# A change to a kernel

A Trainium2 kernel in raw Bass. Each change is traced through the code before it is run; then its result is given, and at the end why.

## The inputs

From the reference program:

~~~python
D_MODEL = 1024
BATCH = 1
SEQ = 1024
DEPTH = 1
DEC_BATCH = 8
DEC_SEQ = 4
PAST_LEN = 2048
PAGE_SIZE = 128
HEAD_DIM = 64
N_HEADS = 8
N_KV_HEADS = 2
GROUP = N_HEADS // N_KV_HEADS
ATTN_WIDTH = N_HEADS * HEAD_DIM
KV_WIDTH = N_KV_HEADS * HEAD_DIM
CMP_BLOCK = 64
CMP_HIDDEN = 128
SEL_BLOCK = CMP_BLOCK
N_SEL = 16
WINDOW = 512
WIN_QBLOCK = 128
SEL_QBLOCK = 64
ROT_DIM = HEAD_DIM // 4
ROPE_THETA = 500000.0
RNN_WIDTH = D_MODEL - ATTN_WIDTH
RNN_BLOCKS = 8
RNN_BLOCK_W = RNN_WIDTH // RNN_BLOCKS
CONV_W = 4
LRU_C = 8.0
D_FF = ((8 * D_MODEL + 3 * 256 - 1) // (3 * 256)) * 256
IN_COLS = 2 * RNN_WIDTH + ATTN_WIDTH + 6 * KV_WIDTH + 3 * N_HEADS
ATTN_SCALE = HEAD_DIM ** -0.5
EPS = 1e-6
NEG_INF = -1e30
FORCE_SCORE = 1e4
kernel_name = 'hymba_rglru_nsa_adaln_step'
~~~

The reference program's inputs, by name, type and shape:

~~~text
x_prompt: float32 [1, 1024, 1024]
x_sample: float32 [8, 4, 1024]
cache_cmp_kv: float32 [1, 160, 128, 2, 2, 64]
cache_sel_kv: float32 [1, 160, 128, 2, 2, 64]
state_win_kv: float32 [1, 8, 512, 2, 2, 64]
state_conv: float32 [1, 8, 3, 512]
state_lru_h: float32 [1, 8, 512]
page_table: int32 [8, 16]
c_prompt: float32 [1, 1024]
c_sample: float32 [8, 1024]
ln1_g: float32 [1, 1024]
ln2_g: float32 [1, 1024]
w_ada: float32 [1, 1024, 6144]
b_ada: float32 [1, 6144]
w_in: float32 [1, 1024, 2328]
conv_w: float32 [1, 4, 512]
conv_b: float32 [1, 512]
lru_wa: float32 [1, 8, 64, 64]
lru_ba: float32 [1, 512]
lru_wx: float32 [1, 8, 64, 64]
lru_bx: float32 [1, 512]
lru_lambda: float32 [1, 512]
cmp_pe: float32 [1, 2, 64, 64]
cmp_w1: float32 [1, 2, 64, 64, 128]
cmp_w2: float32 [1, 2, 128, 64]
gn_rnn: float32 [1, 512]
gn_attn: float32 [1, 512]
w_out: float32 [1, 1024, 1024]
w_gate: float32 [1, 1024, 2816]
w_up: float32 [1, 1024, 2816]
w_down: float32 [1, 2816, 1024]
final_g: float32 [1024]
~~~

## The kernel

This version passes the check below. Parts that the changes do not touch are left out, as marked.

~~~python
import math
from contextlib import ExitStack
import numpy as np
import concourse.bass as bass
from concourse import mybir
F32 = mybir.dt.float32
I32 = mybir.dt.int32
ALU = mybir.AluOpType
ACT = mybir.ActivationFunctionType
AX = mybir.AxisListType.X
ds = bass.ds
P = 128
D_MODEL = 1024
SEQ = 1024
DEC_BATCH = 8
DEC_SEQ = 4
PAST_LEN = 2048
PAGE_SIZE = 128
N_PAGES = PAST_LEN // PAGE_SIZE
HEAD_DIM = 64
N_HEADS = 8
N_KV = 2
GROUP = N_HEADS // N_KV
ATTN_WIDTH = N_HEADS * HEAD_DIM
KV_WIDTH = N_KV * HEAD_DIM
BLOCK = 64
CMP_HIDDEN = 128
N_SEL = 16
WINDOW = 512
ROT_DIM = HEAD_DIM // 4
HALF = ROT_DIM // 2
ROPE_THETA = 500000.0
RNN_WIDTH = D_MODEL - ATTN_WIDTH
RNN_BLOCK_W = RNN_WIDTH // 8
CONV_W = 4
LRU_C = 8.0
D_FF = ((8 * D_MODEL + 3 * 256 - 1) // (3 * 256)) * 256
SCALE = HEAD_DIM ** -0.5
EPS = 1e-6
NEG = -1e30
KD = D_MODEL // P
RS = DEC_BATCH * DEC_SEQ
ROWS = SEQ + RS
TILES = SEQ // P
NG = 3
GR = ROWS // NG
KR = RNN_WIDTH // P
KA = ATTN_WIDTH // P
KF = D_FF // P
COND = 1 + DEC_BATCH
KV_COLS = 6 * KV_WIDTH
NAT_COLS = KV_COLS + 3 * N_HEADS
Q_COL = 2 * RNN_WIDTH
NAT_COL = Q_COL + ATTN_WIDTH
NBP = SEQ // BLOCK
NBS = PAST_LEN // BLOCK
SG = DEC_BATCH // 4
BT = DEC_BATCH // SG
QR = N_KV * DEC_SEQ * GROUP
TP = PAST_LEN // P
WP = WINDOW // P
L_CHUNK = 8
N_LCH = BLOCK // L_CHUNK
ROWF = L_CHUNK * 2 * KV_WIDTH
NFREE = N_SEL - 3
NCAND = NBS - 2
VEC = {}
# ... lines 68 to 73 left out
N_VEC = _at
class Steps:
    def __init__(self, eng, sem):
        self.eng, self.sem, self.base, self.n = eng, sem, 0, 0
    def done(self, ins):
        ins.then_inc(self.sem, 1)
        self.n += 1
    def fence(self):
        self.eng.wait_ge(self.sem, self.base + self.n)
    def then(self, ins):
        self.done(ins)
        self.fence()
    def enter(self, i, per):
        self.start, self.per = self.base + self.n, per
        self.base, self.n = self.start + i * per, 0
    def leave(self, trips):
        assert self.n == self.per, (self.n, self.per)
        self.base, self.n = self.start + trips * self.per, 0
def bcast(ap, axis, n):
    v = ap.unsqueeze(axis)
    shape = list(v.shape)
    shape[axis] = n
    return v.to_broadcast(shape)
def constants():
# ... lines 98 to 101 left out
    pos = np.concatenate([np.arange(SEQ), np.tile(PAST_LEN + np.arange(DEC_SEQ), DEC_BATCH)]).astype(f)
# ... lines 103 to 141 left out
class Ctx:
    def __init__(self, nc, stack, dram):
        self.nc, self.stack, self.dram, self.made = nc, stack, dram, []
        self.psum = stack.enter_context(nc.psum_tensor("banks", [P, 8 * 512], F32))
        self.ps = [self.psum[:, j * 512:(j + 1) * 512] for j in range(8)]
    def sems(self, names):
        made = [self.nc.alloc_semaphore(name=n) for n in names.split()]
        self.made += made
        return made
    def recycle(self):
        self.nc.clear_and_free_semaphores(self.made)
        self.made = []
        self.nc.all_engine_barrier()
def sb(nc, stack, name, shape, dt=F32):
    return stack.enter_context(nc.sbuf_tensor(name, shape, dt))
WC = 4
LATE_WC = 1
EARLY = 2 * KD
def factor_sums(pe, out, w, cT):
    for c in range(KD):
        m = pe.matmul(out, lhsT=cT[:, c, :], rhs=w[:, c, :], start=(c == 0), stop=(c == KD - 1))
    return m
def turn_factors(pe, bank, at, nat, ident, n):
    for m in range(n):
        r = pe.matmul(bank[:, ds(at * COND + m * COND, COND)], lhsT=nat[:, m * P:(m + 1) * P], rhs=ident[0:COND, 0:COND],
                      start=True, stop=True)
    return r
# ... lines 169 to 192 left out
        def _(sp):
            sp.dma_start(ident[:, :], d["ident"]).then_inc(ident_loaded, 16)
            sp.dma_start(c_nat[0:1, :], d["c_prompt"]).then_inc(cond_loaded, 16)
            sp.dma_start(c_nat[1:COND, :], d["c_sample"]).then_inc(cond_loaded, 16)
            for j in range(2):
                sp.dma_start(x_nat[:, 4 * j:4 * j + 4, :],
                             d["x_prompt"][0, 4 * j * P:(4 * j + 4) * P, :].rearrange("(t p) n -> p t n", p=P)
                             ).then_inc(x_loaded[j], 16)
            sp.dma_start(x_nat[0:RS, TILES, :], d["x_sample"].rearrange("b s n -> (b s) n")).then_inc(x_loaded[2], 16)
            for q in range(EARLY // WC):
                sp.dma_start(w[q], w_view[:, :, q * WC * P:(q + 1) * WC * P]).then_inc(w_loaded[q], 16)
# ... lines 204 to 301 left out
def norm_rows(k, tag, parts, sources, outs, adaln=None):
# ... lines 303 to 307 left out
    NPART = len(parts)
# ... lines 309 to 370 left out
def copy_chunk(dst):
    def take(dve, s, i, p, banks, tmp):
        for g in range(NG):
            r = dve.tensor_copy(dst[:, ds(i * 2 + p, 1), g * GR:(g + 1) * GR], banks[g].unsqueeze(1))
            if g < NG - 1:
                s.done(r)
        return r
    take.per = 2 * (NG - 1)
    return take
def rg_lru(k, z_in, z_gate, vec, state, mods, cT, ident):
    nc, ps, d = k.nc, k.ps, k.dram
    SLOTS = KR
# ... lines 383 to 388 left out
    LATE = 6 * KD - EARLY
    ROUNDS = LATE // LATE_WC // SLOTS
    V = {n: vec[:, a:b] for n, (a, b) in VEC.items()}
    LAST = 3 + 3 * DEC_BATCH + 1 + DEC_BATCH
# ... lines 393 to 402 left out
        last = sb(nc, st, "last", [P, KR, LAST])
# ... lines 404 to 426 left out
        def _(pool):
            pool.memset(wa[:, :, :, :], 0.0).then_inc(cleared, 1)
        @block.tensor
        def _(pe):
            def factors(i, p):
                pe.wait_ge(ada_loaded[p], i * 16 + 16)
                pe.wait_ge(ada_copied, i * SLOTS + p + 1)
                factor_sums(pe, ps[6][p % 2 * 32:p % 2 * 32 + COND, 0:LATE_WC * P], w_ada[p], cT).then_inc(ada_summed, 1)
            def turn(i, p):
                pe.wait_ge(ada_copied, i * SLOTS + p + 3)
                turn_factors(pe, ps[7], i * (SLOTS * LATE_WC) + p * LATE_WC, f_nat[:, p, :], ident, LATE_WC).then_inc(ada_turned, 1)
# ... lines 438 to 468 left out
            def take_factors(count):
                for _ in range(count):
                    n = next(blocks)
                    act.wait_ge(ada_summed, SLOTS + n + 1)
                    act.wait_ge(ada_turned, n + 1)
                    act.activation(f_nat[:, n % SLOTS, :], ps[6][n % 2 * 32:n % 2 * 32 + COND, 0:LATE_WC * P], ACT.Copy
                                   ).then_inc(ada_copied, 1)
# ... lines 476 to 566 left out
def keys_and_values(k, hT, qT, qR, kvn, kT, gates, q_plain, q_rot, k_new, v_new, gate_rows, ident, kv_stored):
# ... lines 568 to 572 left out
    HN = NAT_COLS // 2
    T9 = TILES + 1
    with ExitStack() as st:
# ... lines 576 to 583 left out
        def rows_of(t):
            return min(P, ROWS - t * P)
# ... lines 586 to 672 left out
        def _(dve):
# ... lines 674 to 711 left out
            T = [tmp[:, j, :].rearrange("p (t h n) -> p t h n", h=N_KV, n=HALF) for j in range(4)]
# ... lines 713 to 734 left out
def compress(k, ck_s, cv_s, ck_p, cv_p, ident, page_rows, space):
# ... lines 736 to 744 left out
    NPB = NBP + 1
    counts = [P, P, NPB]
    LP = L_CHUNK // 2
    STEPS = (SG + 1) * LP
    TRIPS = N_LCH // 2
    AHEAD = STEPS + 1
# ... lines 751 to 765 left out
        def turn_of(v):
            return v // LP, v % LP
        def source(v, p):
            g, l = turn_of(v)
            n = counts[g]
            buf = (rows[g][p] if g < SG else prows[p][:, :])[0:n, :].rearrange("p (l c n) -> p l c n", c=2, n=KV_WIDTH)
            return buf[:, 2 * l:2 * l + 2], n
        def sums(g, c):
            n = 2 * counts[g]
            return ps[c][:, g * n:(g + 1) * n] if g < SG else ps[2][:, c * n:(c + 1) * n]
# ... lines 776 to 793 left out
        def _(pool):
            pool.memset(zero[:, :], 0.0).then_inc(zero_set, 1)
            pool.memset(w2k[:, :, :], 0.0).then_inc(w2_clear, 1)
            for n in range(N_LCH):
                p = n % 2
                if n >= 2:
                    pool.wait_ge(multiplied, (n - 1) * STEPS + AHEAD)
                for g in range(SG):
                    pool.indirect_dma_start(rows[g][p], None, cmp_rows,
                                            bass.IndirectOffsetOnAxis(ap=page_rows[:, g, n:n + 1], axis=0)
                                            ).then_inc(rows_loaded[g][p], 16)
# ... lines 805 to 864 left out
        def copy_turn(eng, copy, copied, e, i, p, v):
            at = p * STEPS + v
            n = counts[turn_of(v)[0]]
            eng.wait_ge(turned, i * (2 * STEPS) + at + 1)
            eng.wait_ge(multiplied, i * (2 * STEPS) + at - 1 + AHEAD)
            for h in range(N_KV):
                copy(zt[at % 2][e * HEAD_DIM:(e + 1) * HEAD_DIM, :, h * n:(h + 1) * n],
                     ps[4 + 2 * (at % 2) + e][h * HEAD_DIM:(h + 1) * HEAD_DIM, 0:2 * n].rearrange("p (c n) -> p c n", c=2)
                     ).then_inc(copied, 1)
        @block.scalar
        def _(act):
            with act.Fori(0, TRIPS) as i:
                for p in range(2):
                    for v in range(STEPS):
                        copy_turn(act, lambda o, x: act.activation(o, x, ACT.Copy), copied_a, 1, i, p, v)
            act.wait_ge(bias_ready, 1)
            for c in range(2):
                for g in range(SG + 1):
                    dst = hid[:, c, g, :] if g < SG else hid_p[:, c, :]
                    act.activation(dst, sums(g, c), ACT.Gelu_apprx_tanh, bias=bias[:, c:c + 1]
                                   ).then_inc(hid_ready, 1)
# ... lines 886 to 904 left out
def prompt_attention(k, qT, qR, kvn, kT, gates, ck_p, cv_p, attn, ident):
# ... lines 906 to 911 left out
    WT = WINDOW // P
    units = [(t, h, br) for t in range(TILES) for h in range(N_KV) for br in (1, 2)]
    tiles_of = [list(range(t + 1)) if br == 1 else list(range(max(0, t - WT), t + 1)) for t, h, br in units]
    U = len(units)
# ... lines 916 to 918 left out
    HT = TILES // 2
    with ExitStack() as st:
# ... lines 921 to 923 left out
        Q = [sb(nc, st, f"q_rot{h}", [P, SEQ]) for h in range(N_KV)]
        QC = [sb(nc, st, f"q_plain{h}", [P, SEQ]) for h in range(N_KV)]
# ... lines 926 to 937 left out
        def _(sp):
            sp.dma_start(diag[:, :], d["mask_diag"]).then_inc(masks_loaded, 16)
            sp.dma_start(tail[:, :], d["mask_tail"]).then_inc(masks_loaded, 16)
            sp.dma_start(cmask[:, :, :].rearrange("p t n -> p (t n)"), d["mask_cmp"]).then_inc(masks_loaded, 16)
            sp.wait_ge(v_clear, 1)
            for j in range(HT * N_KV):
                sp.dma_start(vx[j * NBP:(j + 1) * NBP, j, :], cv_p[:, (j % N_KV) * HEAD_DIM:(j % N_KV + 1) * HEAD_DIM]
                             ).then_inc(v_spread, 16)
        @block.gpsimd
        def _(pool):
            pool.memset(vx[:, :, :], 0.0).then_inc(v_clear, 1)
# ... lines 949 to 1022 left out
                        turn(u - 2)
                    if u >= 3:
                        pv(u - 3)
        @block.scalar
        def _(act):
            with act.Fori(0, KA) as i:
                def exp(u):
                    act.wait_ge(max_ready, i * U + u + 1)
                    if u >= 2:
                        act.wait_ge(turned0, i * U + u - 1)
                        if second[u - 2]:
                            act.wait_ge(turned1, i * C1 + upto[u - 2])
                    n = len(tiles_of[u]) * P
                    if u >= 4:
                        act.wait_ge(merged, i * U + u - 3)
                    act.activation(probs[u % 2][:, 0:n], psum[:, (u % 2) * 1024:(u % 2) * 1024 + n], ACT.Exp,
                                   bias=nmax[:, u % 4:u % 4 + 1], accum_out=den[:, u % 4:u % 4 + 1]).then_inc(probs_ready, 1)
                def copy(u):
                    act.wait_ge(turned0, i * U + u + 1)
                    if u >= 2:
                        act.wait_ge(out_summed, i * U + u - 1)
                    n = min(len(tiles_of[u]), 4) * P
                    act.activation(pT[u % 2][:, 0:n], ps[4][:, 0:n], ACT.Copy).then_inc(copied0, 1)
                act.wait_ge(cmp_shifted, i + 1)
                act.activation(cs[:, :, :, :], cs[:, :, :, :], ACT.Exp).then_inc(cmp_exp, 1)
                for u in range(U + 2):
                    if u < U:
                        exp(u)
                    if u >= 2:
                        copy(u - 2)
        @block.vector
        def _(dve):
            s = Steps(dve, stepped)
            for h in range(N_KV):
                other = slice((1 - h) * HEAD_DIM, (2 - h) * HEAD_DIM)
                s.done(dve.memset(Q[h][other, :], 0.0))
                s.done(dve.memset(QC[h][other, :], 0.0))
            s.fence()
            dve.wait_ge(masks_loaded, 48)
            for dst, src in ((diag_b, diag), (tail_b, tail), (ident_b, ident)):
                dve.tensor_copy(dst[:, :], src[:, :]).then_inc(masks_cast, 1)
            per = 2 + 7 + 2 * U
            with dve.Fori(0, KA) as i:
                s.enter(i, per)
                def top(u):
                    dve.wait_ge(scored, i * U + u + 1)
                    if u >= 4:
                        dve.wait_ge(probs_ready, i * U + u - 3)
                    n = len(tiles_of[u]) * P
                    dve.tensor_reduce(nmax[:, u % 4:u % 4 + 1], psum[:, (u % 2) * 1024:(u % 2) * 1024 + n], AX, ALU.max,
                                      negate=True).then_inc(max_ready, 1)
                def copy(u):
                    if second[u]:
                        dve.wait_ge(turned1, i * C1 + upto[u])
                        if u >= 2:
                            dve.wait_ge(out_summed, i * U + u - 1)
                        n = len(tiles_of[u]) * P
                        dve.tensor_copy(pT[u % 2][:, 512:n], ps[5][:, 0:n - 512]).then_inc(copied1, 1)
                def merge(u):
                    t, h, br = units[u]
                    j = slice(u % 4, u % 4 + 1)
                    dve.wait_ge(probs_ready, i * U + u + 1)
                    s.then(dve.reciprocal(coef[:, j], den[:, j]))
                    s.then(dve.tensor_tensor(coef[:, j], coef[:, j], gsel[:, t, br, h:h + 1], ALU.mult))
                    dve.wait_ge(out_summed, i * U + u + 1)
                    out = attn[:, t, ds(i * HEAD_DIM + h * GROUP * HEAD_DIM, HEAD_DIM)]
                    if u:
                        dve.wait_ge(merged, i * U + u)
                    dve.scalar_tensor_tensor(out, ps[6 + u % 2][:, 0:HEAD_DIM], coef[:, j], out, ALU.mult, ALU.add
                                             ).then_inc(merged, 1)
                for h in range(N_KV):
                    part = slice(h * HEAD_DIM, (h + 1) * HEAD_DIM)
                    for dst, src in ((Q, qR), (QC, qT)):
                        dve.tensor_scalar(dst[h][part, :], src[part, ds(i, 1), 0:SEQ].rearrange("p a n -> p (a n)"), SCALE,
                                          None, ALU.mult).then_inc(staged, 1)
                for h in range(N_KV):
                    s.done(dve.tensor_copy(gsel[:, :, :, h], gates[:, 0:TILES, :].rearrange("p t (b h) -> p t b h", b=3)[
                        :, :, :, ds(i + h * GROUP, 1)].rearrange("p t b h -> p t (b h)")))
                dve.wait_ge(cmp_scored, i + 1)
                scores = ps[6][:, 0:TILES * N_KV * NBP].rearrange("p (t h n) -> p t h n", h=N_KV, n=NBP)
                s.then(dve.tensor_tensor(cs[:, :, :, :], scores, bcast(cmask[:, :, :], 2, N_KV), ALU.add))
                s.then(dve.tensor_reduce(cst[:, 0, :, :], cs[:, :, :, :], AX, ALU.max))
                s.then(dve.tensor_scalar(cst[:, 0, :, :], cst[:, 0, :, :], -1e29, None, ALU.max))
                dve.tensor_tensor(cs[:, :, :, :], cs[:, :, :, :], bcast(cst[:, 0, :, :], 3, NBP), ALU.subtract
                                  ).then_inc(cmp_shifted, 1)
                dve.wait_ge(cmp_exp, i + 1)
                s.then(dve.tensor_reduce(cst[:, 1, :, :], cs[:, :, :, :], AX, ALU.add))
                s.then(dve.tensor_scalar(cst[:, 1, :, :], cst[:, 1, :, :], 1e-30, None, ALU.max))
                s.then(dve.reciprocal(cst[:, 1, :, :], cst[:, 1, :, :]))
                s.then(dve.tensor_tensor(cst[:, 1, :, :], cst[:, 1, :, :], gsel[:, :, 0, :], ALU.mult))
                dve.tensor_tensor(cs[:, :, :, :], cs[:, :, :, :], bcast(cst[:, 1, :, :], 3, NBP), ALU.mult
                                  ).then_inc(cmp_probs, 1)
                top(0)
                top(1)
                dve.wait_ge(cmp_turned, i + 1)
                dve.tensor_copy(cT[:, :, :], ps[7][:, 0:2 * P].rearrange("p (a n) -> p a n", a=2)).then_inc(cmp_copied, 1)
                for j in range(2):
                    dve.wait_ge(cmp_summed, i * 2 + j + 1)
                    for h in range(N_KV):
                        r = dve.tensor_copy(attn[:, j * HT:(j + 1) * HT, ds(i * HEAD_DIM + h * GROUP * HEAD_DIM, HEAD_DIM)],
                                            ps[6 + j][:, :].rearrange("p (t h n) -> p t h n", h=N_KV, n=HEAD_DIM)[:, :, h, :])
                        r.then_inc(cmp_merged if h else merged_half, 1)
                dve.wait_ge(cmp_merged, i * 2 + 2)
                dve.wait_ge(merged_half, i * 2 + 2)
                for u in range(2, U + 3):
                    if u < U:
                        top(u)
                    if u < U + 2:
                        copy(u - 2)
                    if u >= 3:
                        merge(u - 3)
                s.leave(KA)
            dve.wait_ge(merged, KA * U)
def sample_attention(k, q_plain, q_rot, k_new, v_new, gate_rows, ck_s, cv_s, page_parts, attn, ident, space, win_space,
                     score_space):
    nc, ps, d = k.nc, k.ps, k.dram
    (masks_loaded, kv_loaded, win_loaded, consts_set, misc_summed, misc_taken, k_turned, k_copied_v, k_copied_a, k_used,
     chunk_taken, exp_ready, exp_done, cmp_norm, probs_scaled, p_turned, p_copied_v, p_copied_a, p_used, kv_used, opened, out_done,
     out_taken, out_stored, out_back, stepped) = k.sems(" ".join("s7_" + n for n in (
         "masks_loaded kv_loaded win_loaded consts_set misc_summed misc_taken k_turned k_copied_v k_copied_a k_used "
         "chunk_taken exp_ready exp_done cmp_norm probs_scaled p_turned p_copied_v p_copied_a p_used kv_used opened out_done "
         "out_taken out_stored out_back stepped").split()))
    NS, NW = PAST_LEN + RS, WINDOW + RS
    CH = 5
    UN = CH * BT
    TURNS = [("cmp", 0, 0, False), ("win", 0, 4, False), ("win", 4, 1, True)] + [
        ("sel", 4 * j, 4, False) for j in range(4)] + [("sel", 16, 1, True)]
    NT = len(TURNS)
    SLOTTED = [0, 1, 2, NT - 1]
    NU = len(SLOTTED)
    MISC = 4
    runs = d["cache_sel_kv"][0].rearrange("a (r t) c h d -> (a r) (t c h d)", t=TP)
    with ExitStack() as st:
        kv = sb(nc, st, "past_kv", [P, BT, TP, 2 * KV_WIDTH])
        wkv = win_space[:, 0:BT * WP * 2 * KV_WIDTH].rearrange("p (b t n) -> p b t n", b=BT, t=WP)
        kTs = [sb(nc, st, f"kTs{j}", [P, 512]) for j in range(4)]
        sel, win = score_space[:, 0:NS], score_space[:, NS:NS + NW]
        cmp_ = sb(nc, st, "cmp_scores", [P, NBS])
        cmp_g = sb(nc, st, "cmp_gated", [P, NBS])
        pT = [score_space[:, NS + NW + j * 4 * P:NS + NW + (j + 1) * 4 * P].rearrange("p (t n) -> p t n", t=4)
              for j in range(2)]
        zero = sb(nc, st, "s_zero", [P, QR])
        mask_new = sb(nc, st, "mask_new", [P, SG, RS])
        at = NS + NW + 2 * 4 * P
        mask_win = score_space[:, at:at + WP * P]
        square = NCAND * NCAND
        earlier = space[:, 0:square].rearrange("p (a b) -> p a b", a=NCAND)
        ranks = space[:, square:3 * square].rearrange("p (x a b) -> p x a b", x=2, a=NCAND)
        same = space[:, 3 * square:3 * square + P]
        out = space[0:QR, 3 * square + P:3 * square + P + 512]
        imp = sb(nc, st, "importance", [P, NBS])
        rank = sb(nc, st, "rank", [P, NCAND])
        unselected = sb(nc, st, "unselected", [P, NBS])
        stat = sb(nc, st, "s_stat", [P, 3, 3])
        block = st.enter_context(nc.Block())
        rows_of = {"cmp": cmp_g, "win": win, "sel": sel}
        def unit(w):
            return w // BT, w % BT
        def copied(eng, count_v, count_a, n, base):
            eng.wait_ge(count_a if n % 2 else count_v, base + n // 2 + 1)
        @block.sync
        def _(sp):
            for dst, name in ((mask_new[:, :, :].rearrange("p g n -> p (g n)"), "mask_new"), (mask_win[:, :], "mask_win"),
                              (same, "same_query"), (space[:, 0:square], "earlier")):
                sp.dma_start(dst, d[name]).then_inc(masks_loaded, 16)
            for g in range(SG):
                if g:
                    sp.wait_ge(p_used, NU * (g - 1) + 3)
                for b in range(BT):
                    sp.dma_start(wkv[:, b, :, :], d["state_win_kv"][0, g * BT + b].rearrange("(p t) c h d -> p t (c h d)", p=P)
                                 ).then_inc(win_loaded, 16)
                sp.wait_ge(out_taken, g + 1)
                sp.dma_start(d["attn_scratch"][g].rearrange("r b n -> r (b n)"), out).then_inc(out_stored, 16)
                sp.wait_ge(out_stored, 16 * (g + 1))
                for b in range(BT):
                    for h in range(N_KV):
                        src = d["attn_scratch"][g, h * DEC_SEQ * GROUP:(h + 1) * DEC_SEQ * GROUP, b,
                                                h * HEAD_DIM:(h + 1) * HEAD_DIM].rearrange("(s q) n -> s q n", q=GROUP)
                        row = (g * BT + b) * DEC_SEQ
                        sp.dma_start(attn[row:row + DEC_SEQ, TILES, h * GROUP * HEAD_DIM:(h + 1) * GROUP * HEAD_DIM].rearrange(
                            "s (q n) -> s q n", q=GROUP), src).then_inc(out_back, 16)
            sp.wait_ge(out_back, 16 * SG * BT * N_KV)
        @block.gpsimd
        def _(pool):
            pool.memset(zero[:, :], 0.0).then_inc(consts_set, 1)
            for g in range(SG):
                for b in range(BT):
                    n = g * BT + b
                    if g:
                        pool.wait_ge(kv_used, n - BT + 1)
                    pool.indirect_dma_start(kv[:, b, :, :].rearrange("p t n -> p (t n)"), None, runs,
                                            bass.IndirectOffsetOnAxis(ap=page_parts[:, n:n + 1], axis=0)).then_inc(kv_loaded, 16)
            pool.wait_ge(kv_loaded, 16 * DEC_BATCH)
        @block.tensor
        def _(pe):
            pe.wait_ge(consts_set, 1)
            pe.wait_ge(masks_loaded, 64)
            for g in range(SG):
                def misc(m, product):
                    if g * MISC + m:
                        pe.wait_ge(misc_taken, g * MISC + m)
                    product().then_inc(misc_summed, 1)
                def over_samples(rhs_of, lhs, cols):
                    def product():
                        for b in range(BT):
                            r = pe.matmul(ps[7][:, 0:cols], lhsT=lhs[:, g * BT + b, :], rhs=rhs_of(b), start=(b == 0),
                                          stop=(b == BT - 1))
                        return r
                    return product
                def turn_k(w):
                    c, b = unit(w)
                    n = g * UN + w
                    if n >= 2:
                        copied(pe, k_copied_v, k_copied_a, n - 2, 0)
                    if w == 0:
                        pe.wait_ge(win_loaded, 16 * BT * (g + 1))
                    if w == BT:
                        pe.wait_ge(kv_loaded, 16 * BT * (g + 1))
                    src = wkv if c == 0 else kv
                    for j in range(4):
                        m = pe.transpose(ps[2 + n % 2][:, j * P:(j + 1) * P], src[:, b, (max(c - 1, 0) * 4 + j), 0:KV_WIDTH],
                                         ident[:, :])
                    m.then_inc(k_turned, 1)
                def score(w):
                    c, b = unit(w)
                    n = g * UN + w
                    at = g * CH + c
                    copied(pe, k_copied_v, k_copied_a, n, 0)
                    if b == 0 and at >= 2:
                        pe.wait_ge(chunk_taken, at - 1)
                    pe.matmul(ps[at % 2][:, :], lhsT=q_rot[:, g * BT + b, :], rhs=kTs[n % 4][:, :], start=(b == 0),
                              stop=(b == BT - 1)).then_inc(k_used, 1)
                def turn_p(j):
                    br, tile, count, new = TURNS[j]
                    n = g * NT + j
                    if n >= 2:
                        copied(pe, p_copied_v, p_copied_a, n - 2, 0)
                    if br == "cmp":
                        m = pe.transpose(ps[4 + n % 2][0:NBS, 0:P], cmp_g[:, :], ident[:, :])
                    elif new:
                        m = pe.transpose(ps[4 + n % 2][0:RS, 0:P], rows_of[br][:, tile * P:tile * P + RS], ident[:, :])
                    else:
                        for i in range(count):
                            m = pe.transpose(ps[4 + n % 2][:, i * P:(i + 1) * P], rows_of[br][:, (tile + i) * P:(tile + i + 1) * P],
                                             ident[:, :])
                    m.then_inc(p_turned, 1)
                def pv(j):
                    br, tile, count, new = TURNS[j]
                    n = g * NT + j
                    copied(pe, p_copied_v, p_copied_a, n, 0)
                    for i in range(max(count, 1)):
                        for b in range(BT):
                            col = slice(b * QR, (b + 1) * QR)
                            if br == "cmp":
                                lhs, rhs = pT[n % 2][0:NBS, 0, col], cv_s[:, g * BT + b, :]
                            elif new:
                                lhs, rhs = pT[n % 2][0:RS, 0, col], v_new[:, 0 if br == "sel" else 1, :]
                            else:
                                lhs, rhs = pT[n % 2][:, i, col], wkv[:, b, tile + i, KV_WIDTH:2 * KV_WIDTH]
                            m = pe.matmul(ps[6][0:QR, b * P:(b + 1) * P], lhsT=lhs, rhs=rhs, start=False, stop=False,
                                          skip_group_check=True)
                    m.then_inc(p_used, 1)
                def pv_past(b):
                    for i in range(TP):
                        m = pe.matmul(ps[6][0:QR, b * P:(b + 1) * P], lhsT=sel[:, i * P + b * QR:i * P + (b + 1) * QR],
                                      rhs=kv[:, b, i, KV_WIDTH:2 * KV_WIDTH], start=False, stop=False, skip_group_check=True)
                    m.then_inc(kv_used, 1)
                def units(a, b):
                    turn_k(a)
                    for w in range(a, b):
                        if w + 1 < b:
                            turn_k(w + 1)
                        score(w)
                if g:
                    pe.wait_ge(out_taken, g)
                pe.matmul(ps[6][0:QR, :], lhsT=zero[:, :], rhs=mask_win[:, :], start=True, stop=False, skip_group_check=True
                          ).then_inc(opened, 1)
                misc(0, over_samples(lambda b: ck_s[:, (g * BT + b) * NBS:(g * BT + b + 1) * NBS], q_plain, NBS))
                units(0, BT)
                misc(1, over_samples(lambda b: k_new[:, 1, :], q_rot, RS))
                pe.wait_ge(cmp_norm, g + 1)
                misc(2, lambda: pe.matmul(ps[7][:, 0:NBS], lhsT=same, rhs=cmp_[:, :], start=True, stop=True))
                pe.wait_ge(probs_scaled, 3 * g + 1)
                turn_p(0)
                units(BT, UN)
                misc(3, over_samples(lambda b: k_new[:, 0, :], q_rot, RS))
                pv(0)
                pe.wait_ge(probs_scaled, 3 * g + 2)
                turn_p(1)
                turn_p(2)
                pv(1)
                pv(2)
                pe.wait_ge(probs_scaled, 3 * g + 3)
                turn_p(3)
                for j in range(4, NT):
                    turn_p(j)
                pv(NT - 1)
                copied(pe, p_copied_v, p_copied_a, g * NT + NT - 2, 0)
                for b in range(BT):
                    pv_past(b)
                pe.matmul(ps[6][0:QR, :], lhsT=zero[:, :], rhs=mask_win[:, :], start=False, stop=True, skip_group_check=True
                          ).then_inc(out_done, 1)
        def copy_k(eng, copy, count, g, w):
            n = g * UN + w
            eng.wait_ge(k_turned, n + 1)
            if n >= 4:
                eng.wait_ge(k_used, n - 3)
            copy(kTs[n % 4][:, :], ps[2 + n % 2]).then_inc(count, 1)
        def copy_p(eng, copy, count, g, j):
            n = g * NT + j
            br, tile, c, new = TURNS[j]
            eng.wait_ge(p_turned, n + 1)
            if j in SLOTTED and g * NU + SLOTTED.index(j) >= 2:
                eng.wait_ge(p_used, g * NU + SLOTTED.index(j) - 1)
            if j not in SLOTTED:
                copy(sel[:, tile * P:(tile + c) * P], ps[4 + n % 2]).then_inc(count, 1)
            elif br == "cmp" or new:
                copy(pT[n % 2][0:RS, 0, :], ps[4 + n % 2][0:RS, 0:P]).then_inc(count, 1)
            else:
                copy(pT[n % 2][:, :, :], ps[4 + n % 2].rearrange("p (a n) -> p a n", a=4)).then_inc(count, 1)
        @block.scalar
        def _(act):
            def copy(o, x):
                return act.activation(o, x, ACT.Copy)
            for g in range(SG):
                def exp(j, rows):
                    act.wait_ge(exp_ready, 3 * g + j + 1)
                    act.activation(rows, rows, ACT.Exp, bias=stat[:, j, 0:1], scale=SCALE, accum_out=stat[:, j, 1:2]
                                   ).then_inc(exp_done, 1)
                exp(0, cmp_[:, :])
                for w in (1, 3):
                    copy_k(act, copy, k_copied_a, g, w)
                exp(1, win[:, :])
                for w in range(BT + 1, UN, 2):
                    copy_k(act, copy, k_copied_a, g, w)
                exp(2, sel[:, :])
                for j in range(NT):
                    if j % 2:
                        copy_p(act, copy, p_copied_a, g, j)
        @block.vector
        def _(dve):
            s = Steps(dve, stepped)
            dve.wait_ge(masks_loaded, 64)
            for g in range(SG):
                def take_misc(m, op):
                    dve.wait_ge(misc_summed, g * MISC + m + 1)
                    op().then_inc(misc_taken, 1)
                    dve.wait_ge(misc_taken, g * MISC + m + 1)
                def top(j, rows):
                    s.then(dve.tensor_reduce(stat[:, j, 0:1], rows, AX, ALU.max))
                    dve.tensor_scalar(stat[:, j, 0:1], stat[:, j, 0:1], -SCALE, None, ALU.mult).then_inc(exp_ready, 1)
                def weight(j, gate, rows, dst):
                    s.then(dve.reciprocal(stat[:, j, 2:3], stat[:, j, 1:2]))
                    if j == 0:
                        dve.tensor_scalar(cmp_[:, :], cmp_[:, :], stat[:, j, 2:3], None, ALU.mult).then_inc(cmp_norm, 1)
                        dve.wait_ge(cmp_norm, g + 1)
                        dve.tensor_scalar(dst, rows, gate_rows[:, g, gate:gate + 1], None, ALU.mult).then_inc(probs_scaled, 1)
                    else:
                        s.then(dve.tensor_tensor(stat[:, j, 2:3], stat[:, j, 2:3], gate_rows[:, g, gate:gate + 1], ALU.mult))
                        dve.tensor_scalar(dst, rows, stat[:, j, 2:3], None, ALU.mult).then_inc(probs_scaled, 1)
                def take_chunk(c):
                    at = g * CH + c
                    dve.wait_ge(k_used, g * UN + BT * (c + 1))
                    bank = ps[at % 2]
                    if c == 0:
                        dve.tensor_tensor(win[:, 0:WINDOW], bank, mask_win[:, :], ALU.add).then_inc(chunk_taken, 1)
                    else:
                        lay = "p (t k r) -> p t k r"
                        dve.tensor_tensor(sel[:, (c - 1) * 512:c * 512].rearrange(lay, t=4, r=4), bank.rearrange(lay, t=4, r=4),
                                          bcast(bcast(unselected[:, :], 1, 4), 3, 4), ALU.add).then_inc(chunk_taken, 1)
                if g:
                    dve.wait_ge(p_turned, NT * g)
                take_misc(0, lambda: dve.tensor_copy(cmp_[:, :], ps[7][:, 0:NBS]))
                top(0, cmp_[:, :])
                dve.wait_ge(exp_done, 3 * g + 1)
                weight(0, 0, cmp_[:, :], cmp_g[:, :])
                for w in (0, 2):
                    copy_k(dve, dve.tensor_copy, k_copied_v, g, w)
                take_chunk(0)
                take_misc(1, lambda: dve.tensor_tensor(win[:, WINDOW:NW], ps[7][:, 0:RS], mask_new[:, g, :], ALU.add))
                dve.wait_ge(chunk_taken, g * CH + 1)
                top(1, win[:, :])
                take_misc(2, lambda: dve.tensor_copy(imp[:, :], ps[7][:, 0:NBS]))
                cand = imp[:, 1:1 + NCAND]
                a, b = bcast(cand, 1, NCAND), bcast(cand, 2, NCAND)
                s.done(dve.tensor_tensor(ranks[:, 0, :, :], a, b, ALU.is_gt))
                s.then(dve.tensor_tensor(ranks[:, 1, :, :], a, b, ALU.is_equal))
                s.then(dve.tensor_tensor(ranks[:, 1, :, :], ranks[:, 1, :, :], earlier[:, :, :], ALU.mult))
                s.then(dve.tensor_tensor(ranks[:, 0, :, :], ranks[:, 0, :, :], ranks[:, 1, :, :], ALU.add))
                s.done(dve.memset(unselected[:, :], 0.0))
                s.then(dve.tensor_reduce(rank[:, :], ranks[:, 0, :, :], AX, ALU.add))
                s.then(dve.tensor_scalar(unselected[:, 1:1 + NCAND], rank[:, :], float(NFREE), NEG, ALU.is_ge, ALU.mult))
                if g:
                    dve.wait_ge(kv_used, BT * g)
                for w in range(BT, UN):
                    if w % 2 == 0:
                        copy_k(dve, dve.tensor_copy, k_copied_v, g, w)
                    if w % BT == BT - 1:
                        take_chunk(w // BT)
                take_misc(3, lambda: dve.tensor_tensor(sel[:, PAST_LEN:NS], ps[7][:, 0:RS], mask_new[:, g, :], ALU.add))
                dve.wait_ge(exp_done, 3 * g + 2)
                weight(1, 2, win[:, :], win[:, :])
                dve.wait_ge(chunk_taken, (g + 1) * CH)
                top(2, sel[:, :])
                dve.wait_ge(exp_done, 3 * g + 3)
                weight(2, 1, sel[:, :], sel[:, :])
                for j in range(0, NT, 2):
                    copy_p(dve, dve.tensor_copy, p_copied_v, g, j)
                dve.wait_ge(out_done, g + 1)
                dve.tensor_copy(out, ps[6][0:QR, :]).then_inc(out_taken, 1)
def turn_attention(k, attn, merged, ident):
    nc, ps = k.nc, k.ps
    turned, copied_v, copied_a = k.sems("s8_turned s8_copied_v s8_copied_a")
    with nc.Block() as block:
        @block.tensor
        def _(pe):
            for t in range(TILES + 1):
                n = min(P, ROWS - t * P)
                if t >= 4:
                    pe.wait_ge(copied_a if t % 2 else copied_v, (t - 4) // 2 + 1)
                for c in range(KA):
                    m = pe.transpose(ps[t % 4][:, c * P:c * P + n], attn[0:n, t, c * P:(c + 1) * P], ident[0:n, 0:n])
                m.then_inc(turned, 1)
        def copy(eng, op, count, odd):
            for t in range(odd, TILES + 1, 2):
                n = min(P, ROWS - t * P)
                eng.wait_ge(turned, t + 1)
                op(merged[:, KR:KR + KA, t * P:t * P + n], ps[t % 4].rearrange("p (c n) -> p c n", c=KA)[:, :, 0:n]
                   ).then_inc(count, 1)
        @block.vector
        def _(dve):
            copy(dve, dve.tensor_copy, copied_v, 0)
        @block.scalar
        def _(act):
            copy(act, lambda o, x: act.activation(o, x, ACT.Copy), copied_a, 1)
def add_gated(xT, gate):
    def take(dve, s, i, p, banks, tmp):
        for g in range(NG):
            (a, b), rest = prompt_split(g)
            o = xT[:, ds(i * 2 + p, 1), a:b].rearrange("p a n -> p (a n)")
            s.done(dve.scalar_tensor_tensor(o, banks[g][:, 0:b - a], gate[:, ds(i * 2 + p, 1), 0:1].rearrange("p a n -> p (a n)"),
                                            o, ALU.mult, ALU.add))
            if rest:
                r0 = rest[0] - g * GR
                s.then(dve.tensor_tensor(tmp.rearrange("p (b s) -> p b s", s=DEC_SEQ),
                                         banks[g][:, r0:GR].rearrange("p (b s) -> p b s", s=DEC_SEQ),
                                         bcast(gate[:, ds(i * 2 + p, 1), 1:COND].rearrange("p a n -> p (a n)"), 2, DEC_SEQ),
                                         ALU.mult))
                o = xT[:, ds(i * 2 + p, 1), rest[0]:rest[1]].rearrange("p a n -> p (a n)")
                r = dve.tensor_tensor(o, o, tmp, ALU.add)
        return r
    take.n_loads, take.per = 1, 2 * (NG + 1)
    return take
def ffn_up(k, hT, hidden, space):
    nc, ps, d = k.nc, k.ps, k.dram
    loaded0, loaded1, used0, used1, gate_summed, summed, silu_done, taken = k.sems(
        "s11_loaded0 s11_loaded1 s11_used0 s11_used1 s11_gate_summed s11_summed s11_silu_done s11_taken")
    loaded, used = [loaded0, loaded1], [used0, used1]
    TRIPS = KF // 2
    BODY = 2 * NG
    views = [d[n][0].rearrange("(k p) n -> p k n", p=P) for n in ("w_gate", "w_up")]
    with ExitStack() as st:
        w = [[sb(nc, st, f"w_ff{j}_{p}", [P, KD, P]) for j in range(2)] for p in range(2)]
        act_g = [space[:, g, 0:GR] for g in range(NG)]
        block = st.enter_context(nc.Block())
        @block.sync
        def _(sp):
            with sp.Fori(0, TRIPS) as i:
                for p in range(2):
                    sp.wait_ge(used[p], i + 1)
                    for j in range(2):
                        sp.dma_start(w[p][j][:, :, :], views[j][:, :, ds(i * (2 * P) + p * P, P)]).then_inc(loaded[p], 16)
        @block.tensor
        def _(pe):
            pe.sem_inc(used[0], 1)
            pe.sem_inc(used[1], 1)
            with pe.Fori(0, TRIPS) as i:
                for p in range(2):
                    pe.wait_ge(loaded[p], i * 32 + 32)
                    for g in range(NG):
                        pe.wait_ge(taken, i * BODY + p * NG + g + 1)
                        for j in range(2):
                            for c in range(KD):
                                m = pe.matmul(ps[2 * g + j][:, 0:GR], lhsT=w[p][j][:, c, :], rhs=hT[:, c, g * GR:(g + 1) * GR],
                                              start=(c == 0), stop=(c == KD - 1))
                            if not j:
                                m.then_inc(gate_summed, 1)
                            elif g < NG - 1:
                                m.then_inc(summed, 1)
                    m.then_inc(used[p], 1)
        @block.scalar
        def _(act):
            with act.Fori(0, TRIPS) as i:
                for p in range(2):
                    for g in range(NG):
                        n = p * NG + g
                        act.wait_ge(gate_summed, i * BODY + n + 1)
                        act.wait_ge(taken, i * BODY + n + 1)
                        act.activation(act_g[g], ps[2 * g][:, 0:GR], ACT.Silu).then_inc(silu_done, 1)
        @block.vector
        def _(dve):
            dve.sem_inc(taken, NG)
            with dve.Fori(0, TRIPS) as i:
                for p in range(2):
                    for g in range(NG):
                        n = p * NG + g
                        dve.wait_ge(silu_done, i * BODY + n + 1)
                        if g < NG - 1:
                            dve.wait_ge(summed, i * (2 * (NG - 1)) + p * (NG - 1) + g + 1)
                        else:
                            dve.wait_ge(used[p], i + 2)
                        dve.tensor_tensor(hidden[:, ds(i * 2 + p, 1), g * GR:(g + 1) * GR], act_g[g].unsqueeze(1),
                                          ps[2 * g + 1][:, 0:GR].unsqueeze(1), ALU.mult).then_inc(taken, 1)
            dve.wait_ge(taken, NG + TRIPS * BODY)
def store_rows(k, yT, ident, win_copied):
    nc, ps, d = k.nc, k.ps, k.dram
    turned, copied_v, copied_a, *rows_stored = k.sems("s14_turned s14_copied_v s14_copied_a s14_stored0 s14_stored1 s14_stored2 s14_stored3")
    with ExitStack() as st:
        y = [sb(nc, st, f"y{j}", [P, D_MODEL]) for j in range(4)]
        block = st.enter_context(nc.Block())
        @block.tensor
        def _(pe):
            for t in range(TILES + 1):
                n = min(P, ROWS - t * P)
                for h in range(2):
                    step = 2 * t + h
                    if step >= 8:
                        pe.wait_ge(copied_a if h else copied_v, (step - 8) // 2 + 1)
                    for c in range(4):
                        m = pe.transpose(ps[step % 8][0:n, c * P:(c + 1) * P], yT[:, 4 * h + c, t * P:t * P + n], ident[:, :])
                    m.then_inc(turned, 1)
        def copy(eng, op, count, h):
            for t in range(TILES + 1):
                n = min(P, ROWS - t * P)
                eng.wait_ge(turned, 2 * t + h + 1)
                if t >= 4:
                    eng.wait_ge(rows_stored[t % 4], 16 * (t // 4))
                op(y[t % 4][0:n, h * 512:(h + 1) * 512], ps[(2 * t + h) % 8][0:n, :]).then_inc(count, 1)
        @block.vector
        def _(dve):
            copy(dve, dve.tensor_copy, copied_v, 0)
        @block.scalar
        def _(act):
            copy(act, lambda o, x: act.activation(o, x, ACT.Copy), copied_a, 1)
        @block.sync
        def _(sp):
            for t in range(TILES + 1):
                n = min(P, ROWS - t * P)
                sp.wait_ge(copied_v, t + 1)
                sp.wait_ge(copied_a, t + 1)
                dst = d["y_prompt"][0, t * P:(t + 1) * P, :] if t < TILES else d["y_sample"].rearrange("b s n -> (b s) n")
                sp.dma_start(dst, y[t % 4][0:n, :]).then_inc(rows_stored[t % 4], 16)
            for j in range(4):
                sp.wait_ge(rows_stored[j], 16 * ((TILES - j) // 4 + 1))
            sp.wait_ge(win_copied, 16)
F32R = mybir.dt.float32r
def split_hi(act, hi, raw):
    return act.activation(hi, raw, ACT.Copy)
def split_lo(dve, lo, raw, hi):
    return dve.tensor_tensor(lo, raw, hi.bitcast(F32), ALU.subtract)
def three_passes(pe, out, w_hi, w_lo, x_hi, x_lo, first, last):
    pe.matmul(out, lhsT=w_hi, rhs=x_hi, start=first, stop=False)
    pe.matmul(out, lhsT=w_hi, rhs=x_lo, start=False, stop=False)
    return pe.matmul(out, lhsT=w_lo, rhs=x_hi, start=False, stop=last)
def project_split(k, tag, KC, H, loads, x_hi, x_lo, source, groups, take, space=None):
    nc, ps = k.nc, k.ps
    KB, NGR = KC // H, len(groups)
    trips, n_dma = sum(n for n, _, _ in loads), loads[0][1]
    names = "loaded0 loaded1 hi_done lo_done used x_hi_done x_lo_done taken0 taken1 stepped"
    loaded0, loaded1, hi_done, lo_done, used, x_hi_done, x_lo_done, taken0, taken1, stepped = k.sems(
        " ".join(f"{tag}_{n}" for n in names.split()))
    loaded, taken = [loaded0, loaded1], [taken0, taken1]
    BODY = 2 * H
    with ExitStack() as st:
        if space is None:
# ... lines 1598 to 1604 left out
        def _(sp):
            start = 0
            for n_trips, _, load in loads:
                with sp.Fori(0, n_trips) as i:
                    for n in range(BODY):
                        sp.wait_ge(lo_done, i * BODY + start * BODY + n + 1)
                        for x in load(sp, i, n // H, n % H, raw[n % 2]):
                            x.then_inc(loaded[n % 2], 16)
                start += n_trips
# ... lines 1614 to 1632 left out
            def hi(i, n):
                act.wait_ge(loaded[n % 2], (i * H + n // 2) * (16 * n_dma) + 16 * n_dma)
                act.wait_ge(used, i * BODY + n + 1)
                split_hi(act, w_hi[n % 2][:, :, :], raw[n % 2]).then_inc(hi_done, 1)
# ... lines 1637 to 1648 left out
            def lo(i, n):
                dve.wait_ge(hi_done, i * BODY + n + 1)
                split_lo(dve, w_lo[n % 2][:, :, :], raw[n % 2], w_hi[n % 2][:, :, :]).then_inc(lo_done, 1)
            def trip(i, last):
                s.enter(i, take.per) if not last else None
                for n in range(BODY):
                    if not (last and n == BODY - 1):
                        lo(i + (n + 1) // BODY, (n + 1) % BODY)
                    if n % H == H - 1:
                        p = n // H
                        dve.wait_ge(used, i * BODY + n + 3)
                        take(dve, s, i, p, [ps[NGR * p + j][:, 0:b - a] for j, (a, b) in enumerate(groups)], tmp[:, p, :]
                             ).then_inc(taken[p], 1)
                s.leave(trips - 1) if not last else None
# ... lines 1663 to 1695 left out
def ffn(k, hT, xT, gate):
# ... lines 1697 to 1702 left out
    UP, HALVES = KF, 2
    HB = KF // HALVES
    DOWN = KD * HALVES
    BLOCKS = UP + DOWN
# ... lines 1707 to 1767 left out
        def rows_of(g):
            return slice(g * GR, (g + 1) * GR)
        @block.scalar
        def _(act):
            def hi(i, per, b, n):
                s = b % 2
                act.wait_ge(loaded[s], i * (per // 2 * 32) + b // 2 * 32 + 32)
                act.wait_ge(used, i * per + b + 1)
                split_hi(act, w_hi[s][:, 0:n, :], raw[s][:, 0:n, :]).then_inc(hi_done, 1)
            def split_rows(g):
                for c in range(KD):
                    split_hi(act, h_hi[:, c, :], hT[:, c, rows_of(g)]).then_inc(h_hi_done, 1)
            def up_trip(i, g, last):
                b0, u0 = g * BLOCKS, g * UP
                for p in range(2):
                    hi(i, 2, b0 + p + 1, HB if last and p else 2 * KD)
                    act.wait_ge(gate_summed, i * 2 + u0 + p + 1)
                    act.wait_ge(hid_lo_done, i * 2 + u0 + p + 1)
                    act.activation(silu[p][:, :], ps[2 * p][:, 0:GR], ACT.Silu).then_inc(silu_done, 1)
                    act.wait_ge(mixed, i * 2 + u0 + p + 3)
                    split_hi(act, hid_hi[:, ds(i * 2 + p, 1), :], silu[p][:, :].unsqueeze(1)).then_inc(hid_hi_done, 1)
            def down_trip(i, g, last):
                b0 = g * BLOCKS + UP
                for n in range(2 * HALVES):
                    end = last and n == 2 * HALVES - 1
                    if not (end and g == NG - 1):
                        hi(i, 2 * HALVES, b0 + n + 1, 2 * KD if end else HB)
# ... lines 1795 to 1811 left out
            def lo(i, per, b, n):
                q = b % 2
                dve.wait_ge(hi_done, i * per + b + 1)
                split_lo(dve, w_lo[q][:, 0:n, :], raw[q][:, 0:n, :], w_hi[q][:, 0:n, :]).then_inc(lo_done, 1)
            def split_rows(g):
                for c in range(KD):
                    dve.wait_ge(h_hi_done, g * KD + c + 1)
                    split_lo(dve, h_lo[:, c, :], hT[:, c, rows_of(g)], h_hi[:, c, :]).then_inc(h_lo_done, 1)
            def up_trip(i, g, last):
                b0, u0 = g * BLOCKS, g * UP
                for p in range(2):
                    lo(i, 2, b0 + p + 1, HB if last and p else 2 * KD)
                    dve.wait_ge(silu_done, i * 2 + u0 + p + 1)
                    dve.wait_ge(used, i * 2 + b0 + p + 3)
                    dve.tensor_tensor(silu[p][:, :], silu[p][:, :], ps[2 * p + 1][:, 0:GR], ALU.mult).then_inc(mixed, 1)
                    dve.wait_ge(hid_hi_done, i * 2 + u0 + p + 1)
                    split_lo(dve, hid_lo[:, ds(i * 2 + p, 1), :], silu[p][:, :].unsqueeze(1), hid_hi[:, ds(i * 2 + p, 1), :]
                             ).then_inc(hid_lo_done, 1)
            def down_trip(i, g, last, take):
                b0 = g * BLOCKS + UP
                for n in range(2 * HALVES):
                    end = last and n == 2 * HALVES - 1
                    if not (end and g == NG - 1):
                        lo(i, 2 * HALVES, b0 + n + 1, 2 * KD if end else HB)
                    if n % HALVES == HALVES - 1:
                        p = n // HALVES
                        dve.wait_ge(used, i * (2 * HALVES) + b0 + n + 3)
                        take(dve, s, i, p, [ps[4 + p][:, 0:GR]], tmp[:, p, :]).then_inc(taken, 1)
# ... lines 1840 to 1856 left out
def hymba_step(nc, dram):
    with ExitStack() as outer:
# ... lines 1859 to 1869 left out
        dram["gate_scratch"] = nc.dram_tensor("gate_scratch", (N_KV, RS, 3 * GROUP), F32, kind="Internal").ap()
        dram["attn_scratch"] = nc.dram_tensor("attn_scratch", (SG, QR, BT, KV_WIDTH), F32, kind="Internal").ap()
        V = {n: vec[:, a:b] for n, (a, b) in VEC.items()}
        def factor(j):
            return mods[:, j * KD:(j + 1) * KD, :]
        w_in = dram["w_in"][0].rearrange("(k p) n -> p k n", p=P)
        hT = sb(nc, outer, "hT", [P, KD, ROWS])
# ... lines 1877 to 1895 left out
        KB = KD // 2
        def load_z(sp, i, p, h, w):
            at = i * (2 * P) + p * P
            return [sp.dma_start(w[:, q * KB // 2:(q + 1) * KB // 2, :],
                                 w_in[:, h * KB + q * KB // 2:h * KB + (q + 1) * KB // 2, ds(at, P)]) for q in range(2)]
        def load_q(sp, i, p, h, w):
            at = i * (2 * HEAD_DIM) + Q_COL + p * HEAD_DIM
            return [sp.dma_start(w[:, :, q * HEAD_DIM:(q + 1) * HEAD_DIM],
                                 w_in[:, h * KB:(h + 1) * KB, ds(at + q * GROUP * HEAD_DIM, HEAD_DIM)]) for q in range(2)]
# ... lines 1905 to 1948 left out
_INS = ['x_prompt', 'x_sample', 'cache_cmp_kv', 'cache_sel_kv', 'state_win_kv', 'state_conv', 'state_lru_h',
# ... lines 1950 to 1952 left out
_OUTS = [("y_prompt", (1, SEQ, D_MODEL)), ("y_sample", (DEC_BATCH, DEC_SEQ, D_MODEL)),
# ... lines 1954 to 1958 left out
def kernel(**inputs):
# ... lines 1960 to 1965 left out
    for name, a in laid.items():
        arrays[f"in_{name}"] = a
        dram[name] = nc.dram_tensor(f"in_{name}", a.shape, mybir.dt.from_np(a.dtype), kind="ExternalInput").ap()
    for name, shape in _OUTS:
        dram[name] = nc.dram_tensor(f"out_{name}", shape, F32, kind="ExternalOutput").ap()
# ... lines 1971 to 1974 left out
~~~

## The check

Each version is built for the chip and then run in the instruction-level simulator with its race detector on. The run must end, and the outputs must be finite and agree with the reference within bounds. A version can fail by a data race, a semaphore race, a deadlock, NaN or inf, wrong values, a read of memory that it has not written, or a refusal by the build. The simulator fills memory that was never written with NaN and refuses most reads of bytes that still belong to an earlier tile.

## Change 1, to the kernel above

~~~diff
--- before.py
+++ after.py
@@ -1185,12 +1185,16 @@
             for dst, name in ((mask_new[:, :, :].rearrange("p g n -> p (g n)"), "mask_new"), (mask_win[:, :], "mask_win"),
                               (same, "same_query"), (space[:, 0:square], "earlier")):
                 sp.dma_start(dst, d[name]).then_inc(masks_loaded, 16)
-            for g in range(SG):
+            def load_window(g):
                 if g:
                     sp.wait_ge(p_used, NU * (g - 1) + 3)
                 for b in range(BT):
                     sp.dma_start(wkv[:, b, :, :], d["state_win_kv"][0, g * BT + b].rearrange("(p t) c h d -> p t (c h d)", p=P)
                                  ).then_inc(win_loaded, 16)
+            load_window(0)
+            for g in range(SG):
+                if g + 1 < SG:
+                    load_window(g + 1)
                 sp.wait_ge(out_taken, g + 1)
                 sp.dma_start(d["attn_scratch"][g].rearrange("r b n -> r (b n)"), out).then_inc(out_stored, 16)
                 sp.wait_ge(out_stored, 16 * (g + 1))
~~~

### Trace

1. The diff has one hunk, in the sync block of `sample_attention`.
 - The window loop becomes `load_window(g)`. It touches `wkv` (in `win_space`), waits on `p_used`, and increments `win_loaded`.
 - `load_window(0)` now precedes the loop. Inside trip g, `load_window(g + 1)` precedes `sp.wait_ge(out_taken, g + 1)`, the store of `out` to `attn_scratch[g]`, and the `out_back` copies.
 - No shape, tensor or semaphore is new.

2. Sync order by hand: DEC_BATCH = 8, so SG = 2 and BT = 4.
 - Before: load window 0; wait `out_taken` 1; store `out`; wait `out_stored` 16; eight `out_back` DMAs; wait `p_used` 3; load window 1; wait `out_taken` 2; store; and so on.
 - After: load window 0; wait `p_used` 3; load window 1; wait `out_taken` 1; store; wait `out_stored` 16; eight copies; wait `out_taken` 2; store; wait `out_stored` 32; eight copies.
 - Trip g = 1 loads nothing, since `g + 1 < SG` is false. Window indices stay 0 and 1.

3. Does window 1 overwrite `wkv` while group 0 still reads it?
 - `load_window(1)` waits for `NU * (g - 1) + 3` = 3.
 - `m.then_inc(p_used, 1)` fires once per `pv`, in the order pv(0), pv(1), pv(2), pv(7), so 3 means pv(0) to pv(2) are done.
 - Readers of `wkv` in group 0 are `turn_k` for w = 0..3 and pv(1), whose TURNS entry is `("win", 0, 4, False)`. pv(2) reads `v_new`.
 - The Trainium skill's TensorE page states that matmuls complete in program order, so the count of 3 covers all of these reads. Closed by that wait.

4. Can `win_loaded` be met by the wrong DMAs?
 - PE waits for 64 at w = 0 of group 0, and for 128 at w = 0 of group 1.
 - Group 1's increments start only after `p_used` reaches 3, which PE reaches after passing its wait for 64. All four group 0 loads have therefore landed, and 128 needs all eight. No mixing.

5. Does the earlier wait on `p_used` 3 deadlock?
 - Up to pv(2) of group 0, PE needs `win_loaded` 64, `kv_loaded` 64, `masks_loaded` 64 and the compute engines' counts.
 - Sync issues the masks and window 0 before it blocks; `kv` is loaded by gpsimd. Nothing there needs the store, so the wait is met.

6. Which orders did the old position of window 1 supply? The staging area is `out = space[0:QR, 3 * square + P:3 * square + P + 512]`, a single buffer for both groups.
 - Writer: `dve.tensor_copy(out, ps[6][0:QR, :]).then_inc(out_taken, 1)`.
 - Reader: `sp.dma_start(d["attn_scratch"][g]..., out).then_inc(out_stored, 16)`.
 - The group 0 read follows its write through `out_taken` 1. The open question is whether the group 1 write follows the group 0 read.

7. The group 1 write is preceded on the vector queue by `dve.wait_ge(out_done, g + 1)`, that is 2.
 - `out_done` 2 comes from PE at the end of group 1. PE's waits there are `out_taken` 1 (a DVE count), `win_loaded` 128, `kv_loaded` 128, and the counts of DVE and ACT.
 - `out_stored` is waited on only by sync, at 16 and 32. No DVE, ACT, PE or gpsimd line waits on it or on `out_back`.
 - In the old order, sync waited for `out_stored` 16 before issuing window 1. PE's wait for 128 then carried that to `out_done` 2, so the DVE write came after the read.
 - In the new order, window 1 is issued before the store. `win_loaded` 128 can be reached with the store not yet issued.

8. Does another path restore it?
 - gpsimd's second `kv` loads wait on `kv_used` from PE only. `misc_taken`, `k_used`, `chunk_taken` and `exp_done` are all raised by compute engines.
 - `out_taken` 1 releases both the store and PE's group 1, but says nothing about the store's completion.
 - The skill's DMA page gives the completion semaphore as the ordering a kernel author has, and here no chain leads from it to DVE.
 - So DVE's group 1 copy into `out` and the group 0 DMA's read of `out` are unordered: a write after read on the same SBUF bytes.

9. Remaining places.
 - `ps[6]` is reopened in group 1 after `pe.wait_ge(out_taken, g)`, unchanged.
 - `attn_scratch[g]` and the rows of `attn` differ per group, and each readback follows `out_stored` 16·(g+1).
 - The final wait `16 * SG * BT * N_KV` = 256 still covers sixteen DMAs.

10. Weighing: the `wkv` reuse, the counts and progress all close. The reuse of `out` loses its only ordering, which ran through window 1's late load. In time, the store would usually finish long before group 1 ends, so values would likely be right; but the missing order holds on every schedule, and the race detector should report it. The forecast is a data race on `out`.

Verdict before the run: it fails with a data race (chance of passing: 8 in 100).

### Result

The version failed with a data race.

~~~text
RaceCondition: Single-core race (core 0)
WRITE(hT) without proper synchronization with prior op READ(hT) that updates s7_out_stored to 16, but this WRITE only waited on s7_out_stored >= 0 since its last clear or decrement (8 increments before that are not counted). The prior op is SDMA packets on HWDGE queue of SP (qSPDynamicHW) engines 0,1,2,3,4,5,6,7,8,9,10,11,12,13,14,15 (#182 on engine 0).
Prior Instruction I-4873 :  SP DMACopy wait:S[s7_out_taken]>=1 out=[dt.float32@attn_scratch_set:[[512, 32], [1, 512]]] in=[dt.float32@hT_set+7436:[[8448, 32], [1, 512]]] queue=qSPDynamicHW mode=Copy oob_is_err=True cce_op=AluOpType.bypass single_packet=False ant_dge_precooked=True  update:S[s7_out_stored]+=16
Current Instruction I-5823 : DVE TensorCopy wait:S[s7_out_done]>=2 out=[dt.float32@hT_set+7436:[[8448, 32], [1, 512]]] in=[dt.float32@banks_set+3072:[[4096, 32], [1, 512]]]  update:S[s7_out_taken]++1
~~~

## Trying a fix

Steps 7 and 8 found this fault: I-4873 is the group 0 store reading `out` in hT, and I-5823 is group 1's copy, waiting on `s7_out_done` 2 but counting none of `s7_out_stored`. DVE must wait for 16 before that copy; the early window load can stay.

~~~diff
--- before.py
+++ after.py
@@ -1434,4 +1434,6 @@
                     copy_p(dve, dve.tensor_copy, p_copied_v, g, j)
                 dve.wait_ge(out_done, g + 1)
+                if g:
+                    dve.wait_ge(out_stored, 16 * g)
                 dve.tensor_copy(out, ps[6][0:QR, :]).then_inc(out_taken, 1)
 def turn_attention(k, attn, merged, ident):
~~~

The wait for `out_stored` 16 puts the whole group 0 store before group 1's write. That store needs `out_taken` 1 and `p_used` 3, both from group 0, so no cycle arises. The next increments of `out_stored` follow `out_taken` 2, which comes after this wait, so the count is unambiguous. No space changes. The remaining risk is a second race hidden by the first, though the `wkv` reuse is covered by `p_used` 3. Chance of passing: 94 in 100.

The patched version passed the check.

The run confirms that the added wait for `out_stored` 16 removes the race and that no second one was hidden behind it; the patched version was not run on a chip. The patch cures the fault: DVE's second write to `out` now follows the whole group 0 store. It keeps the early load of window 1 and gives up only the freedom to rewrite `out` before that store completes. The printed lines show no other place to mend.

## Why change 1 failed

The rule that decides the case comes from the code and the message: a rewrite of a single staging buffer by a compute engine must wait for the pending DMA read of it. The skill's DMA page agrees that completion semaphores give this order. Before the change, window 1's late load carried the store's completion to DVE. A chip lacks the order too, so the store could send group 1 values; the long gap makes that unlikely, and it is not run.

The trace in hindsight. The forecast was right. Steps 6 to 8 decided it, and they hold: step 7 found that only sync waits on `out_stored`, and that the old order reached DVE through `win_loaded` 128; step 8 found no other path. The message confirms the pair and the missing wait. The patched version passes with the early window load in place, which supports steps 3 to 5 in the simulator: the reuse of `wkv` and progress hold.

To carry over. When a prefetch is moved ahead of a store on a DMA-issuing queue, check whether its completion count was carrying the store's completion to the engine that rewrites the buffer which the store reads. If so, and no other chain carries it, the order must be given again, by that engine's own wait on the store or through a count that follows the store's completion.
